# One transformer-style block: modulated norms, bidirectional linear recurrence, gated feed-forward

A Trainium2 kernel in Tile, and a series of changes to it. Each change is traced through the code, then its result is given.

`sweep1` walks a list of `rec`, `gate` and `z` jobs over four 512-token segments plus a 256-token context, building most of the modulation vectors, the normalised inputs, the convolved recurrence inputs and the forward scans; the last segment's backward scan is done there too. Each large matrix product takes operands split into high and low F32R parts, most of them through `mm3`, and is accumulated in one of seven PSUM banks of tag `ps`, then read out by the scalar or vector engine. Intermediate results go to DRAM tiles `d_g`, `d_hf`, `d_ab`, `d_rec`, `d_rg` and `d_x1`, or stay in SBUF through `self.rec`. `sweep2` walks the segments from last to first, finishing the backward scans in `back` beside the output projection, second norm and feed-forward matmuls. Dependences between accesses to a tile follow the order in which the code issues them, tags with a fixed `bufs` count recycle slots, and `table` chains most table activations in code order.

## The inputs

The reference program's inputs, by name, type and shape:

~~~text
x: float32 [1, 2048, 1024]
c: float32 [1, 1024]
ctx: float32 [1, 256, 1024]
c_ctx: float32 [1024]
mod_w: float32 [1, 1024, 6144]
mod_b: float32 [1, 6144]
norm_mix_g: float32 [1, 1024]
norm_ffn_g: float32 [1, 1024]
ffn_w_gu: float32 [1, 1024, 5632]
ffn_w_down: float32 [1, 2816, 1024]
lru_w_in: float32 [1, 1024, 2560]
lru_conv_w: float32 [1, 4, 1280]
lru_conv_b: float32 [1, 1280]
lru_gate_w: float32 [1, 2, 2, 10, 128, 128]
lru_gate_b: float32 [1, 2, 2, 1280]
lru_lambda: float32 [1, 2, 1280]
lru_w_out: float32 [1, 1280, 1024]
na_w_qkv: float32 [0, 1024, 3072]
na_q_norm_g: float32 [0, 64]
na_k_norm_g: float32 [0, 64]
na_rpb: float32 [0, 16, 15, 31]
na_w_o: float32 [0, 1024, 1024]
hg_w_in: float32 [0, 1024, 5120]
hg_lb_logits: float32 [1, 1024]
hg_norm_g: float32 [0, 128]
hg_w_o: float32 [0, 1024, 1024]
~~~

## The kernel

This version passes the check below.

~~~python
import concourse.bass as bass
import concourse.tile as tile
from concourse import mybir
from concourse.masks import make_identity
F32 = mybir.dt.float32
F32R = mybir.dt.float32r
I32 = mybir.dt.int32
AF = mybir.ActivationFunctionType
ALU = mybir.AluOpType
PSUM = bass.MemoryType.PSUM
P = 128
D = 1024
KD = D // P
R = 1280
NB = R // P
FF = 2816
NF = FF // P
T = 2048
C = 512
NC_ = T // C
TC = 256
EPS = 1e-6
LRU_C = 8.0
class ByTag:
    def __init__(self, pools, groups):
        self.pool = {t: p for p, g in zip(pools, groups) for t in g}
    def tile(self, shape, dtype, *, tag, **kw):
        return self.pool[tag].tile(shape, dtype, tag=tag, **kw)
class Trunk:
    def __init__(self, tc, io):
        self.tc, self.nc, self.io = tc, tc.nc, io
        self.last_table = None
    def table(self, ins):
        if self.last_table is not None:
            self.tc.add_manual_dep(
                ins.ins, self.last_table,
                mybir.DependencyInfo(mybir.DependencyClass.NoSync, mybir.DependencyReason.DATA),
                reason="order of activation tables")
        self.last_table = ins.ins.name
        return ins
    def act(self, out, in_, func, bias=0.0, scale=1.0):
        return self.table(self.nc.scalar.activation(out, in_, func, bias=bias, scale=scale))
    def split_w(self, raw, name, eng_h=None, eng_l=None):
        nc = self.nc
        n = raw.shape[-1]
        pool, b = (self.wp, 3) if n == 1024 else (self.te, 2)
        h = pool.tile([P, n], F32R, tag=f"wh{n}", name=f"wh_{name}", bufs=b)
        l = pool.tile([P, n], F32R, tag=f"wl{n}", name=f"wl_{name}", bufs=b)
        if eng_h == "v":
            nc.vector.tensor_copy(h, raw)
        else:
            nc.scalar.copy(h, raw)
        (eng_l or nc.vector).tensor_tensor(out=l, in0=raw, in1=h.bitcast(F32), op=ALU.subtract)
        return h, l
    def unit(self, src, name, **kw):
        n = src.shape[-1]
        pool, b = (self.wp, 3) if n == 1024 else (self.te, 1)
        with self.tc.high_priority(offset=self.w_off):
            raw = pool.tile([P, n], F32, tag=f"raw{n}", name=f"raw_{name}", bufs=b)
            self.nc.sync.dma_start(raw, src)
            return self.split_w(raw, name, **kw)
    def mm3(self, ps, w, x, first, last, shared=False):
        mm = self.nc.tensor.matmul
        mm(ps, w[0], x[0], start=first, stop=False, skip_group_check=shared)
        mm(ps, w[0], x[1], start=False, stop=False, skip_group_check=shared)
        mm(ps, w[1], x[0], start=False, stop=last, skip_group_check=shared)
    def bank(self, name, n=C):
        t = self.pp.tile([P, C], F32, tag="ps", name=name, bufs=7)
        return t[:, :n]
    def rstd_of(self, ss, name):
        nc = self.nc
        n = ss.shape[-1]
        sm = lambda s, dt=F32: self.sp.tile([P, n], dt, tag=f"rs_{s}{n}", name=f"{name}_{s}", bufs=2)
        m, y, q, sh = sm("m"), sm("y"), sm("q"), sm("i", I32)
        v = nc.vector
        v.tensor_scalar(out=m, in0=ss, scalar1=1.0 / D, scalar2=EPS, op0=ALU.mult, op1=ALU.add)
        v.tensor_scalar(out=sh, in0=m.bitcast(I32), scalar1=1, scalar2=None, op0=ALU.arith_shift_right)
        v.tensor_scalar(out=y.bitcast(I32), in0=sh, scalar1=-1, scalar2=0x5F3759DF, op0=ALU.mult, op1=ALU.add)
        for _ in range(3):
            v.tensor_tensor(out=q, in0=y, in1=y, op=ALU.mult)
            v.tensor_tensor(out=q, in0=q, in1=m, op=ALU.mult)
            v.tensor_scalar(out=q, in0=q, scalar1=-0.5, scalar2=1.5, op0=ALU.mult, op1=ALU.add)
            v.tensor_tensor(out=y, in0=y, in1=q, op=ALU.mult)
        return y
    def spread(self, y, name):
        nc = self.nc
        n = y.shape[-1]
        diag = self.sp.tile([P, n, P], F32, tag="diag", name=f"{name}_diag", bufs=1)
        nc.vector.tensor_tensor(
            out=diag, in0=self.ident.unsqueeze(1).broadcast_to((P, n, P)),
            in1=y.unsqueeze(2).broadcast_to((P, n, P)), op=ALU.mult)
        ps = self.bank(f"{name}_bc", n * P)
        nc.tensor.matmul(ps, self.ones, diag.rearrange("p n t -> p (n t)"), start=True, stop=True)
        return ps
    def bc_sbuf(self, ps, name):
        n = ps.shape[-1]
        bc = self.sp.tile([P, C], F32, tag="bc", name=f"bc{name}", bufs=2)[:, :n]
        self.nc.scalar.copy(bc, ps)
        return bc
    def constants(self):
        nc, cp, io = self.nc, self.cp, self.io
        self.ident = cp.tile([P, P], F32, name="ident")
        make_identity(nc, self.ident)
        self.ones = cp.tile([P, P], F32, name="ones")
        nc.vector.memset(self.ones, 1.0)
        def load(key, shape):
            t = cp.tile(list(shape), F32, name=f"c_{key}")
            nc.sync.dma_start(t, io[key])
            return t
        cc = load("cc", (P, KD, 2))
        self.mod_b = load("mod_b", (P, 48))
        self.g_mix = load("g_mix", (P, KD))
        self.g_ffn = load("g_ffn", (P, KD))
        self.sc = cp.tile([P, KD, 2], F32, name="silu_c")
        self.act(self.sc, cc, AF.Silu)
        self.mb1 = cp.tile([P, 48], F32, name="mod_b1")
        nc.vector.tensor_scalar_add(self.mb1, self.mod_b, 1.0)
    def constants_rest(self):
        nc, cp, io = self.nc, self.cp, self.io
        def load(key, shape):
            t = cp.tile(list(shape), F32, name=f"c_{key}")
            nc.sync.dma_start(t, io[key])
            return t
        self.conv_w = load("conv_w", (P, NB, 4))
        self.conv_b = load("conv_b", (P, NB))
        self.gate_b = load("gate_b", (P, 2, 2, NB))
        lam = load("lam", (P, 2 * NB))
        v = nc.vector
        t = lambda s: cp.tile([P, 2 * NB], F32, name=f"sp_{s}")
        m, e, z, z2, p = t("m"), t("e"), t("z"), t("z2"), t("p")
        v.tensor_scalar(out=m, in0=lam, scalar1=-1.0, scalar2=0.0, op0=ALU.mult, op1=ALU.max)
        v.tensor_scalar(out=e, in0=lam, scalar1=-1.0, scalar2=None, op0=ALU.mult)
        v.tensor_tensor(out=e, in0=e, in1=lam, op=ALU.min)
        self.act(e, e, AF.Exp)
        v.tensor_scalar_add(z2, e, 2.0)
        v.reciprocal(z2, z2)
        v.tensor_tensor(out=z, in0=e, in1=z2, op=ALU.mult)
        v.tensor_tensor(out=z2, in0=z, in1=z, op=ALU.mult)
        v.memset(p, 2.0 / 17)
        for k in range(15, 0, -2):
            v.tensor_tensor(out=p, in0=p, in1=z2, op=ALU.mult)
            v.tensor_scalar_add(p, p, 2.0 / k)
        v.tensor_tensor(out=p, in0=p, in1=z, op=ALU.mult)
        v.tensor_tensor(out=p, in0=p, in1=m, op=ALU.add)
        self.c_a = cp.tile([P, 2, NB], F32, name="c_a")
        self.c_t = cp.tile([P, 2, NB], F32, name="c_t")
        v.tensor_scalar_mul(self.c_a.rearrange("p d n -> p (d n)"), p, -LRU_C)
        v.tensor_scalar_mul(self.c_t.rearrange("p d n -> p (d n)"), p, 0.5 * LRU_C)
        self.state = cp.tile([P, 2, NB], F32, name="state")
        self.halo = cp.tile([P, NB, 4], F32, name="halo")
        self.edge = cp.tile([P, NB, 3, 2], F32, name="edge")
    def mod_first(self):
        nc = self.nc
        self.A = self.cp.tile([P, KD, 2], F32, name="A_mix")
        self.B = self.cp.tile([P, KD, 2], F32, name="B_mix")
        z = self.wp.tile([P, KD, P], F32, tag="raw1024", name="mod_z", bufs=3)
        nc.gpsimd.memset(z, 0.0)
        st = self.te.tile([P, KD, P], F32R, tag="xtok", name="mod_st", bufs=1)
        nc.vector.tensor_copy(z[:, :, 0:2], self.sc)
        nc.vector.tensor_copy(st, z)
        nc.vector.tensor_tensor(out=st[:, :, 2:4], in0=self.sc, in1=st[:, :, 0:2].bitcast(F32), op=ALU.subtract)
        sel = self.cp.tile([P, 2], F32, name="sel")
        nc.vector.tensor_tensor(out=sel, in0=self.ident[:, 0:2], in1=self.ident[:, 2:4], op=ALU.add)
        self.mod_st, self.sel = st, sel
    def mod_quarter(self, q):
        nc, st, sel = self.nc, self.mod_st, self.sel
        ps = self.bank(f"ps_mod{q}")
        for k in range(KD):
            raw = self.tp.tile([P, C], F32, tag="i", name=f"raw_modf{q}_{k}", bufs=self.ni)
            nc.sync.dma_start(raw, self.io["mod_f"][q, k])
            h = self.tp.tile([P, C], F32R, tag="a", name=f"wh_modf{q}_{k}", bufs=self.na)
            l = self.tp.tile([P, C], F32R, tag="a", name=f"wl_modf{q}_{k}", bufs=self.na)
            nc.scalar.copy(h, raw)
            nc.vector.tensor_tensor(out=l, in0=raw, in1=h.bitcast(F32), op=ALU.subtract)
            for w in (h, l):
                nc.tensor.matmul(ps, st[:, k, :], w, start=(k == 0 and w is h), stop=(k == KD - 1 and w is l))
        rows = self.tp.tile([P, C], F32, tag="g", name=f"mod_rows{q}", bufs=2)
        nc.scalar.copy(rows, ps)
        pc = self.pp.tile([P, C], F32, tag="st", name=f"ps_modc{q}", bufs=1)[:, :8].rearrange("p (i s) -> p i s", s=2)
        for i in range(4):
            nc.tensor.matmul(pc[:, i, :], rows[:, i * P : (i + 1) * P], sel,
                             start=(i == 0), stop=(i == 3), skip_group_check=True)
        kb, part = (q // 2) * 4, q % 2
        ks = slice(kb, kb + 4)
        wide = lambda t: t.unsqueeze(2).broadcast_to((P, 4, 2))
        if part == 0:
            nc.vector.tensor_tensor(out=self.B[:, ks, :], in0=pc, in1=wide(self.mod_b[:, ks]), op=ALU.add)
        else:
            nc.vector.tensor_tensor(out=self.A[:, ks, :], in0=pc, in1=wide(self.mb1[:, KD + kb : KD + kb + 4]),
                                    op=ALU.add)
            nc.vector.tensor_tensor(out=self.A[:, ks, :], in0=self.A[:, ks, :], in1=wide(self.g_mix[:, ks]),
                                    op=ALU.mult)
    def mod_rest(self, m):
        nc = self.nc
        if m == 2 * KD:
            self.modv = self.cp.tile([P, 32], F32, name="modv")
        raw = self.wp.tile([P, KD, P], F32, tag="raw1024", name=f"raw_mod{m}", bufs=3)
        nc.sync.dma_start(raw, self.io["mod_w"][m])
        acc = self.te.tile([P, P], F32, tag="macc", name=f"macc{m}", bufs=2)
        nc.vector.tensor_scalar_mul(acc, raw[:, 0, :], self.sc[:, 0, 0:1])
        for kk in range(1, KD):
            nc.vector.scalar_tensor_tensor(out=acc, in0=raw[:, kk, :], scalar=self.sc[:, kk, 0:1],
                                           in1=acc, op0=ALU.mult, op1=ALU.add)
        return lambda: self.mod_rest_sum(m, acc)
    def mod_rest_sum(self, m, acc):
        nc = self.nc
        ps = self.pp.tile([P, C], F32, tag="st", name=f"ps_modr{m}", bufs=1)[:, :1]
        nc.tensor.matmul(ps, acc, self.ones[:, :1], start=True, stop=True)
        j = m - 2 * KD
        nc.vector.tensor_scalar_add(self.modv[:, j : j + 1], ps, self.mod_b[:, m : m + 1])
        if m == 5 * KD - 1:
            self.A2 = self.cp.tile([P, KD], F32, name="A_ffn")
            nc.vector.scalar_tensor_tensor(out=self.A2, in0=self.modv[:, 16:24], scalar=1.0,
                                           in1=self.g_ffn, op0=ALU.add, op1=ALU.mult)
    def norm1_stats(self, seg):
        nc = self.nc
        n = C // P
        ss = self.sp.tile([P, n], F32, tag=f"ss{n}", name=f"ss{seg}", bufs=2)
        for j in range(n):
            t0 = seg * C + j * P
            xt = self.te.tile([P, D], F32, tag="xtok", name=f"xtok{seg}_{j}", bufs=1)
            nc.sync.dma_start(xt, self.io["x"][t0 : t0 + P])
            nc.scalar.activation(xt, xt, AF.Square, accum_out=ss[:, j : j + 1])
        return self.rstd_of(ss, f"rstd{seg}")
    def norm1_first(self, seg):
        nc = self.nc
        n = TC if seg < 0 else C
        src = self.io["ctx_t"] if seg < 0 else self.io["x_t"][seg]
        xs = []
        w = C // n
        for k in range(0, KD, w):
            if seg < 0:
                t = self.te.tile([P, w, n], F32, tag="u", name=f"xc{k}", bufs=self.nu)
            else:
                t = self.tp.tile([P, w, n], F32, tag="r", name=f"x0_{k}", bufs=self.nr)
            nc.sync.dma_start(t, src[:, k : k + w, :])
            xs += [t[:, j, :] for j in range(w)]
        acc = self.tp.tile([P, C], F32, tag="X", name=f"acc{seg}", bufs=2)[:, :n]
        for k in range(KD):
            sq = acc
            if k:
                sq = self.tp.tile([P, C], F32, tag="g", name=f"sq{seg}_{k}", bufs=2)[:, :n]
            nc.scalar.activation(sq, xs[k], AF.Square)
            if k:
                (nc.vector if seg < 0 else nc.gpsimd).tensor_tensor(out=acc, in0=acc, in1=sq, op=ALU.add)
        return acc, xs
    def norm1_sums(self, seg, acc):
        nc = self.nc
        n = acc.shape[-1] // P
        ps = self.bank(f"ss_ps{seg}", n)
        for j in range(n):
            nc.tensor.matmul(ps[:, j : j + 1], acc[:, j * P : (j + 1) * P], self.ones[:, :1],
                             start=(j == 0), stop=(j == n - 1), skip_group_check=True)
        return self.rstd_of(ps, f"rstd{seg}")
    def norm1_apply(self, seg, bc, xs=None, ks=range(KD)):
        nc = self.nc
        s = 1 if seg < 0 else 0
        n = TC if seg < 0 else C
        out = []
        for k in ks:
            if xs is None:
                xr = self.te.tile([P, C], F32, tag="xr", name=f"xr{seg}_{k}", bufs=3)
                nc.sync.dma_start(xr, self.io["x_t"][seg][:, k, :])
            else:
                xr = xs[k]
            nc.vector.scalar_tensor_tensor(out=xr, in0=xr, scalar=self.A[:, k, s : s + 1], in1=bc,
                                           op0=ALU.mult, op1=ALU.mult)
            if seg < 0:
                hl = self.hp.tile([P, 2, TC], F32R, tag="hx", name=f"hc{k}", bufs=self.nh)
                h, l = hl[:, 0, :], hl[:, 1, :]
            else:
                h = self.hp.tile([P, C], F32R, tag="hx", name=f"hh{seg}_{k}", bufs=self.nh)
                l = self.hp.tile([P, C], F32R, tag="hx", name=f"hl{seg}_{k}", bufs=self.nh)
            b = self.B[:, k, s : s + 1]
            nc.scalar.activation(h, xr, AF.Identity, bias=b, scale=1.0)
            nc.vector.scalar_tensor_tensor(out=l, in0=xr, scalar=b, in1=h.bitcast(F32),
                                           op0=ALU.add, op1=ALU.subtract)
            out.append((h, l))
        return out
    def slot(self, tag, seg, n, w, dt=F32):
        if seg >= 0:
            return self.te.tile([P, C + 2], dt, tag=tag, name=f"{tag}{seg}_{n}", bufs=self.nu)[:, :w]
        if n % 2 == 0:
            self.packed[tag] = self.te.tile([P, 2, TC], dt, tag=tag, name=f"{tag}c_{n}", bufs=self.nu)
        return self.packed[tag][:, n % 2]
    def gate_slot(self, tag, seg, n, d, w):
        bufs = dict(r=self.nr, i=self.ni, a=self.na)[tag]
        if seg >= 0:
            return self.tp.tile([P, C + 2], F32, tag=tag, name=f"{tag}{seg}_{n}_{d}", bufs=bufs)[:, :w]
        if d == 0:
            self.packed[tag] = self.tp.tile([P, 2, TC], F32, tag=tag, name=f"{tag}c_{n}", bufs=bufs)
        return self.packed[tag][:, d]
    def u_tiles(self, seg, n, w):
        return (self.slot("u", seg, n, w), self.slot("uh", seg, n, w, F32R), self.slot("ul", seg, n, w, F32R))
    def rec_unit(self, seg, n, w, hx):
        nc = self.nc
        L = TC if seg < 0 else C
        ps = self.bank(f"ps_rec{seg}_{n}", L)
        for k in range(KD):
            ws = slice(k * P, (k + 1) * P)
            self.mm3(ps, (w[0][:, ws], w[1][:, ws]), hx[k], k == 0, k == KD - 1)
        with self.tc.high_priority(offset=150):
            return self.conv(seg, n, ps, L)
    def conv(self, seg, n, ps, L):
        nc = self.nc
        X = self.tp.tile([P, C + 8], F32, tag="X", name=f"X{seg}_{n}", bufs=2)
        if seg <= 0:
            nc.gpsimd.memset(X[:, 0:4], 0.0)
        else:
            nc.gpsimd.tensor_copy(X[:, 0:4], self.halo[:, n, :])
        if seg < 0 or seg == NC_ - 1:
            nc.gpsimd.memset(X[:, 4 + L : 6 + L], 0.0)
        nc.scalar.copy(X[:, 4 : 4 + L], ps)
        if 0 <= seg < NC_ - 1:
            nc.gpsimd.tensor_copy(self.halo[:, n, :], X[:, C : C + 4])
        j0 = 2 if seg <= 0 else 0
        j1 = TC + 2 if seg < 0 else (C + 2 if seg == NC_ - 1 else C)
        w_ = j1 - j0
        u, uh, ul = self.u_tiles(seg, n, w_)
        nc.vector.tensor_scalar(out=u, in0=X[:, j0:j1], scalar1=self.conv_w[:, n, 0:1],
                                scalar2=self.conv_b[:, n : n + 1], op0=ALU.mult, op1=ALU.add)
        for i in range(1, 4):
            nc.vector.scalar_tensor_tensor(out=u, in0=X[:, j0 + i : j1 + i], scalar=self.conv_w[:, n, i : i + 1],
                                           in1=u, op0=ALU.mult, op1=ALU.add)
        nc.vector.tensor_copy(uh, u)
        nc.vector.tensor_tensor(out=ul, in0=u, in1=uh.bitcast(F32), op=ALU.subtract)
        start = 0 if seg <= 0 else seg * C - 2
        return dict(seg=seg, n=n, u=u, uh=uh, ul=ul, w=w_, start=start)
    def gate_unit(self, seg, n, w, hx, direct=False):
        nc = self.nc
        ps = self.bank(f"ps_gate{seg}_{n}")
        for k in range(KD):
            ws = slice(k * P, (k + 1) * P)
            self.mm3(ps, (w[0][:, ws], w[1][:, ws]), hx[k], k == 0, k == KD - 1)
        g = self.tp.tile([P, C], F32, tag="g", name=f"g{seg}_{n}", bufs=2)
        if direct:
            self.act(g, ps, AF.Gelu_apprx_tanh)
            return g
        nc.scalar.copy(g, ps)
        nc.sync.dma_start(self.d_g[n][:, seg * C : (seg + 1) * C], g)
    def z_unit(self, U, gw):
        nc = self.nc
        seg, w, n = U["seg"], U["w"], U["n"]
        U["dirs"] = (0,) if 0 <= seg < NC_ - 1 else (0, 1)
        cuts = [(0, w)] if w <= C else [(0, w - TC), (w - TC, w)]
        U["r"], U["i"] = [], []
        for d in range(2):
            r = self.gate_slot("r", seg, n, d, w)
            i = self.gate_slot("i", seg, n, d, w)
            U["r"].append(r)
            U["i"].append(i)
            for q, dst in ((1, i), (0, r)):
                ws = slice((2 * d + q) * P, (2 * d + q + 1) * P)
                wg = (gw[0][:, ws], gw[1][:, ws])
                for a, b in cuts:
                    ps = self.bank(f"ps_z{seg}_{n}_{d}{q}_{a}", b - a)
                    self.mm3(ps, wg, (U["uh"][:, a:b], U["ul"][:, a:b]), True, True)
                    self.act(dst[:, a:b], ps, AF.Sigmoid, bias=self.gate_b[:, d, q, n : n + 1])
            nc.gpsimd.tensor_tensor(out=i, in0=i, in1=U["u"], op=ALU.mult)
            s0 = U["start"]
            if d not in U["dirs"]:
                nc.sync.dma_start(self.d_ab[n][:, 0, s0 : s0 + w], r)
                nc.sync.dma_start(self.d_ab[n][:, 1, s0 : s0 + w], i)
            elif d == 1 and seg == NC_ - 1:
                nc.gpsimd.tensor_copy(self.edge[:, n, 0, :], r[:, 0:2])
                nc.gpsimd.tensor_copy(self.edge[:, n, 1, :], i[:, 0:2])
    def a_tables(self, units):
        for U in units:
            n = U["n"]
            U["a"] = []
            for d in U["dirs"]:
                a, r = self.gate_slot("a", U["seg"], n, d, U["w"]), U["r"][d]
                U["a"].append(a)
                self.act(a, r, AF.Exp, scale=self.c_a[:, d, n : n + 1])
                self.act(r, r, AF.Tanh, scale=self.c_t[:, d, n : n + 1])
        for U in units:
            for d in U["dirs"]:
                self.act(U["r"][d], U["r"][d], AF.Sqrt)
    def a_unit(self, U):
        nc = self.nc
        seg, n, w, s0 = U["seg"], U["n"], U["w"], U["start"]
        for d in U["dirs"]:
            a, r, i = U["a"][d], U["r"][d], U["i"][d]
            nc.vector.scalar_tensor_tensor(out=r, in0=a, scalar=1.0, in1=r, op0=ALU.add, op1=ALU.mult)
            nc.vector.tensor_tensor(out=r, in0=r, in1=i, op=ALU.mult)
            step = 1 - 2 * d
            nc.vector.tensor_tensor_scan(out=i[:, ::step], data0=a[:, ::step], data1=r[:, ::step],
                                         initial=0.0 if seg < 0 else self.state[:, d, n : n + 1],
                                         op0=ALU.mult, op1=ALU.add)
        h, hb = U["i"]
        if seg < NC_ - 1:
            nc.gpsimd.tensor_copy(self.state[:, 0, n : n + 1], h[:, w - 1 : w])
        if seg < 0:
            nc.gpsimd.tensor_copy(self.state[:, 1, n : n + 1], hb[:, 0:1])
        elif seg == NC_ - 1:
            nc.gpsimd.tensor_copy(self.edge[:, n, 2, :], h[:, 0:2])
            nc.gpsimd.tensor_copy(self.state[:, 1, n : n + 1], hb[:, 2:3])
            nc.vector.tensor_tensor(out=hb[:, 2:], in0=hb[:, 2:], in1=h[:, 2:], op=ALU.add)
            if n < NB - 4:
                nc.sync.dma_start(self.d_rec[n], hb[:, 2:])
            else:
                self.rec[n] = hb[:, 2:]
        else:
            nc.sync.dma_start(self.d_hf[n][:, s0 : s0 + w], h)
    def sweep1(self):
        nc, io = self.nc, self.io
        self.nu, self.nr, self.ni, self.na, self.nh = 5, 9, 9, 6, 24
        self.d_g = [self.dp.tile([P, T], F32, name=f"d_g{n}") for n in range(NB)]
        self.d_hf = [self.dp.tile([P, T], F32, name=f"d_hf{n}") for n in range(NB)]
        self.d_ab = [self.dp.tile([P, 2, T], F32, name=f"d_ab{n}") for n in range(NB)]
        self.d_rec = [self.dp.tile([P, C], F32, name=f"d_rec{n}") for n in range(NB)]
        self.d_rg = [self.dp.tile([P, NB, C], F32, name=f"d_rg{c}") for c in range(NC_)]
        self.d_x1 = [self.dp.tile([P, KD, C], F32, name=f"d_x1{c}") for c in range(NC_)]
        self.packed, self.rec = {}, {}
        self.constants()
        self.mod_first()
        acc, xs = {}, {}
        acc[-1], xs[-1] = self.norm1_first(-1)
        acc[0], xs[0] = self.norm1_first(0)
        self.mod_quarter(0)
        y = {s: self.norm1_sums(s, acc[s]) for s in (-1, 0)}
        self.mod_quarter(1)
        bc = {s: self.bc_sbuf(self.spread(y[s], f"n1_{s}"), f"n1_{s}") for s in (-1, 0)}
        low, high = range(KD // 2), range(KD // 2, KD)
        hx = {s: self.norm1_apply(s, bc[s], xs[s], low) for s in (-1, 0)}
        jobs = []
        ends = {}
        for p in range(NC_):
            sizes = [5, 5] if 0 < p < NC_ - 1 else [3, 3, 3, 1]
            ends[p] = [sum(sizes[: i + 1]) - 1 for i in range(len(sizes))]
            if p < NC_ - 1:
                for n in range(NB):
                    jobs.append(("rec", p, n))
                    if n:
                        jobs += [("gate", p, n - 1), ("z", p, n - 1)]
                jobs += [("gate", p, NB - 1), ("z", p, NB - 1)]
            else:
                jobs += [("rec", p, 0), ("rec", p, 1)]
                gates = 0
                for n in range(2, NB):
                    jobs += [("rec", p, n), ("z", p, n - 2)]
                    if n % 2 == 0:
                        jobs.append(("gate", p, gates))
                        gates += 1
                for n in (NB - 2, NB - 1):
                    jobs += [("gate", p, gates), ("z", p, n)]
                    gates += 1
                jobs += [("gate", p, n) for n in range(gates, NB)]
        work = [j for j in jobs if j[0] != "z"]
        W, ahead = {}, 0
        def fetch(upto):
            nonlocal ahead
            while ahead < len(work) and ahead <= upto:
                k, p, n = work[ahead]
                W[work[ahead]] = self.unit(io["w_rec" if k == "rec" else "w_gate"][n], f"{k}{p}_{n}",
                                           eng_h="v", eng_l=nc.gpsimd)
                ahead += 1
        self.w_off = 0
        fetch(1)
        self.mod_quarter(2)
        self.mod_quarter(3)
        for s in (-1, 0):
            hx[s] += self.norm1_apply(s, bc[s], xs[s], high)
        self.constants_rest()
        rest = list(range(2 * KD, 5 * KD))
        spans = (range(2, 9), range(1, 7), range(1, 7), range(0, 5))
        pend, sums = [], []
        y = None
        for job in jobs:
            kind, p, n = job
            self.w_off = 0 if job == jobs[0] else 200
            if kind != "z":
                fetch(work.index(job) + 2)
            if kind == "rec":
                w = W.pop(job)
                for s in ([-1, 0] if p == 0 else [p]):
                    pend.append(self.rec_unit(s, n, w, hx[s]))
                if p < NC_ - 1 and n == 5:
                    y = self.norm1_stats(p + 1)
                if p < NC_ - 1 and n == 8 + (p == 0):
                    b = self.bc_sbuf(self.spread(y, f"n1_{p + 1}"), f"n1_{p + 1}")
                    hx[p + 1] = self.norm1_apply(p + 1, b)
                for f in sums:
                    f()
                sums = []
                if n in spans[p]:
                    sums.append(self.mod_rest(rest.pop(0)))
            elif kind == "gate":
                direct = p == NC_ - 1 and n >= NB - 4
                g = self.gate_unit(p, n, W.pop(job), hx[p], direct)
                if direct:
                    self.rg_last(n, g)
            else:
                gw = self.unit(io["gate_w"][n], f"gw{p}_{n}", eng_h="v", eng_l=nc.gpsimd)
                units = [U for U in pend if (max(U["seg"], 0), U["n"]) == (p, n)]
                for U in units:
                    self.z_unit(U, gw)
                if n in ends[p]:
                    units = [U for U in pend if (max(U["seg"], 0), U["n"]) <= (p, n)]
                    pend = [U for U in pend if (max(U["seg"], 0), U["n"]) > (p, n)]
                    self.a_tables(units)
                    for U in units:
                        self.a_unit(U)
                if p == NC_ - 1 and n >= NB - 2:
                    for n2 in range(5) if n == NB - 2 else range(5, NB - 4):
                        g = self.te.tile([P, C + 2], F32, tag="u", name=f"g3_{n2}", bufs=self.nu)[:, :C]
                        nc.sync.dma_start(g, self.d_g[n2][:, (NC_ - 1) * C :])
                        self.act(g, g, AF.Gelu_apprx_tanh)
                        self.rg_last(n2, g)
    def temp(self, tags, key, name, two=False):
        tag, bufs = tags[key]
        return self.tp.tile([P, 2, C] if two else [P, C], F32, tag=tag, name=name, bufs=bufs)
    def back_load(self, c, n, tags):
        nc = self.nc
        end = C - 2 if c == NC_ - 2 else C
        cs = slice(c * C, c * C + end)
        t = {k: self.temp(tags, "ld", f"{k}{c}_{n}") for k in ("br", "bi", "bh", "bg")}
        srcs = (self.d_ab[n][:, 0], self.d_ab[n][:, 1], self.d_hf[n])
        for j, (k, src) in enumerate(zip(("br", "bi", "bh"), srcs)):
            nc.sync.dma_start(t[k][:, :end], src[:, cs])
            if end < C:
                nc.vector.tensor_copy(t[k][:, end:], self.edge[:, n, j, :])
        nc.sync.dma_start(t["bg"], self.d_g[n][:, c * C : (c + 1) * C])
        t["ba"] = self.temp(tags, "ld", f"ba{c}_{n}")
        return t
    def back(self, c, units, tags):
        nc = self.nc
        for n, t in units:
            self.act(t["bg"], t["bg"], AF.Gelu_apprx_tanh)
        for n, t in units:
            self.act(t["ba"], t["br"], AF.Exp, scale=self.c_a[:, 1, n : n + 1])
            self.act(t["br"], t["br"], AF.Tanh, scale=self.c_t[:, 1, n : n + 1])
        for n, t in units:
            self.act(t["br"], t["br"], AF.Sqrt)
        for n, t in units:
            a, r, i, hf, g = (t[k] for k in ("ba", "br", "bi", "bh", "bg"))
            nc.vector.scalar_tensor_tensor(out=r, in0=a, scalar=1.0, in1=r, op0=ALU.add, op1=ALU.mult)
            nc.vector.tensor_tensor(out=r, in0=r, in1=i, op=ALU.mult)
            st = self.state[:, 1, n : n + 1]
            nc.vector.tensor_tensor_scan(out=i[:, ::-1], data0=a[:, ::-1], data1=r[:, ::-1],
                                         initial=st, op0=ALU.mult, op1=ALU.add)
            if c > 0:
                nc.vector.tensor_copy(st, i[:, 0:1])
            nc.vector.tensor_tensor(out=hf, in0=hf, in1=i, op=ALU.add)
            nc.vector.tensor_tensor(out=hf, in0=hf, in1=g, op=ALU.mult)
            nc.sync.dma_start(self.d_rg[c][:, n, :], hf)
    def rg_last(self, n, g):
        nc = self.nc
        t = self.rec.get(n)
        if t is None:
            t = self.te.tile([P, C], F32, tag="xr", name=f"rec_{n}", bufs=3)
            nc.sync.dma_start(t, self.d_rec[n])
        nc.vector.tensor_tensor(out=g, in0=t, in1=g, op=ALU.mult)
        nc.sync.dma_start(self.d_rg[NC_ - 1][:, n, :], g)
    def rg_parts(self, c, tags):
        nc = self.nc
        rg = []
        for n in range(NB):
            raw = self.temp(tags, "rgr", f"rgr{c}_{n}")
            nc.sync.dma_start(raw, self.d_rg[c][:, n, :])
            if c == NC_ - 1:
                h, l = (self.ap_.tile([P, C], F32R, tag="act", name=f"rg{s}{c}_{n}", bufs=44) for s in "hl")
            else:
                h, l = (self.hp.tile([P, C], F32R, tag="h2", name=f"rg{s}{c}_{n}", bufs=20) for s in "hl")
            nc.scalar.copy(h, raw)
            nc.vector.tensor_tensor(out=l, in0=raw, in1=h.bitcast(F32), op=ALU.subtract)
            rg.append((h, l))
        return rg
    def x1_of(self, c, d, ps, ts, acc, tags):
        nc = self.nc
        n = ts.stop - ts.start
        x1 = self.temp(tags, "x1", f"x1_{c}_{d}_{ts.start}")[:, :n]
        nc.sync.dma_start(x1, self.io["x_t"][c][:, d, ts])
        nc.vector.scalar_tensor_tensor(out=x1, in0=ps, scalar=self.modv[:, d : d + 1], in1=x1,
                                       op0=ALU.mult, op1=ALU.add)
        nc.sync.dma_start(self.d_x1[c][:, d, ts], x1)
        self.square_sum(c, d, x1, acc, tags)
    def square_sum(self, c, d, x1, acc, tags):
        nc = self.nc
        n = x1.shape[-1]
        if d == 0:
            nc.scalar.activation(acc, x1, AF.Square)
        else:
            sq = self.temp(tags, "sq", f"sq{c}_{d}")[:, :n]
            nc.scalar.activation(sq, x1, AF.Square)
            nc.vector.tensor_tensor(out=acc, in0=acc, in1=sq, op=ALU.add)
    def bc_of(self, c, acc, name):
        nc = self.nc
        n = acc.shape[-1] // P
        ps = self.pp.tile([P, C], F32, tag="st", name=f"ss_ps{name}", bufs=1)[:, :n]
        for j in range(n):
            nc.tensor.matmul(ps[:, j : j + 1], acc[:, j * P : (j + 1) * P], self.ones[:, :1],
                             start=(j == 0), stop=(j == n - 1), skip_group_check=True)
        y = self.rstd_of(ps, f"rstd2_{name}")
        bps = self.spread(y, f"n2_{name}")
        return self.bc_sbuf(bps, name)
    def w_out(self, c, rg, tags):
        acc = self.temp(tags, "acc", f"acc{c}")
        for dg in range(2):
            ps = [self.bank(f"ps_wo{c}_{dg}{i}") for i in range(4)]
            for np_ in range(NB // 2):
                w = self.unit(self.io["w_out"][dg, np_], f"wo{c}_{dg}{np_}")
                for i in range(4):
                    for j in range(2):
                        n = 2 * np_ + j
                        ws = slice(j * C + i * P, j * C + (i + 1) * P)
                        self.mm3(ps[i], (w[0][:, ws], w[1][:, ws]), rg[n], n == 0, n == NB - 1)
            for i in range(4):
                self.x1_of(c, 4 * dg + i, ps[i], slice(0, C), acc, tags)
        return acc
    def w_out_halves(self, c, rg, tags, beside):
        nc = self.nc
        H = C // 2
        both = self.temp(tags, "acc", f"acc{c}")
        for t in range(2):
            ts = slice(t * H, (t + 1) * H)
            acc = both[:, ts]
            ps = [self.bank(f"ps_wo{c}_{t}{i}") for i in range(4)]
            for np_ in range(NB // 2):
                ws2 = [self.unit(self.io["w_out"][dg, np_], f"wo{c}_{t}{dg}{np_}") for dg in range(2)]
                for d in range(KD):
                    for j in range(2):
                        n = 2 * np_ + j
                        w = ws2[d // 4]
                        ws = slice(j * C + (d % 4) * P, j * C + (d % 4 + 1) * P)
                        self.mm3(ps[d // 2][:, (d % 2) * H : (d % 2 + 1) * H], (w[0][:, ws], w[1][:, ws]),
                                 (rg[n][0][:, ts], rg[n][1][:, ts]), n == 0 and d % 2 == 0,
                                 n == NB - 1 and d % 2 == 1, shared=True)
                beside(t, np_)
            for i in range(KD // 2):
                two = self.temp(tags, "x1", f"x1_{c}_{i}_{t}")[:, :].rearrange("p (d t) -> p d t", d=2)
                nc.sync.dma_start(two, self.io["x_t"][c][:, 2 * i : 2 * i + 2, ts])
                for e in range(2):
                    d, x1 = 2 * i + e, two[:, e, :]
                    nc.vector.scalar_tensor_tensor(out=x1, in0=ps[i][:, e * H : (e + 1) * H],
                                                   scalar=self.modv[:, d : d + 1], in1=x1,
                                                   op0=ALU.mult, op1=ALU.add)
                    self.square_sum(c, d, x1, acc, tags)
                nc.sync.dma_start(self.d_x1[c][:, 2 * i : 2 * i + 2, ts], two)
            yield acc
    def norm2(self, c, k, h, l, ts, bc):
        nc = self.nc
        n = ts.stop - ts.start
        x1 = self.tp.tile([P, C], F32, tag="x1", name=f"x1n_{c}_{k}_{ts.start}", bufs=self.nx)[:, :n]
        nc.sync.dma_start(x1, self.d_x1[c][:, k, ts])
        nc.vector.scalar_tensor_tensor(out=x1, in0=x1, scalar=self.A2[:, k : k + 1], in1=bc,
                                       op0=ALU.mult, op1=ALU.mult)
        b = self.modv[:, 8 + k : 9 + k]
        nc.scalar.activation(h[:, ts], x1, AF.Identity, bias=b, scale=1.0)
        nc.vector.scalar_tensor_tensor(out=l[:, ts], in0=x1, scalar=b, in1=h[:, ts].bitcast(F32),
                                       op0=ALU.add, op1=ALU.subtract)
    def h2_tiles(self, c, k):
        return tuple(self.hp.tile([P, C], F32R, tag="h2", name=f"h2{s}{c}_{k}", bufs=20) for s in "hl")
    def up_mm(self, c, f, ab, ps, h2, t=None):
        w = self.unit(self.io["gu"][f, ab], f"gu{c}_{f}_{ab}_{t}")
        ts = slice(0, C) if t is None else slice(t * C // 2, (t + 1) * C // 2)
        for k in range(KD):
            ws = slice(k * P, (k + 1) * P)
            self.mm3(ps[:, ts], (w[0][:, ws], w[1][:, ws]), (h2[k][0][:, ts], h2[k][1][:, ts]),
                     k == 0 and t != 1, k == KD - 1 and t != 0, shared=t is not None)
    def up_act(self, c, f, ps):
        nc = self.nc
        s = self.tp.tile([P, C], F32, tag="silu", name=f"silu{c}_{f}", bufs=2)
        self.act(s, ps[0], AF.Silu)
        nc.vector.tensor_tensor(out=s, in0=ps[1], in1=s, op=ALU.mult)
        h = self.ap_.tile([P, C], F32R, tag="act", name=f"ah{c}_{f}", bufs=44)
        l = self.ap_.tile([P, C], F32R, tag="act", name=f"al{c}_{f}", bufs=44)
        nc.scalar.copy(h, s)
        nc.vector.tensor_tensor(out=l, in0=s, in1=h.bitcast(F32), op=ALU.subtract)
        return h, l
    def ffn_up(self, c, h2, after, second_half=None):
        out, split = [], 0
        if second_half:
            split = 3
            ps = [[self.bank(f"ps_gu{c}_{f}_{ab}") for ab in range(2)] for f in range(split)]
            for t in range(2):
                for f in range(split):
                    for ab in range(2):
                        self.up_mm(c, f, ab, ps[f][ab], h2, t)
                    if (t, f) == (0, 1):
                        second_half()
            out = [self.up_act(c, f, ps[f]) for f in range(split)]
        for f in range(split, NF):
            ps = [self.bank(f"ps_gu{c}_{f}_{ab}") for ab in range(2)]
            for ab in range(2):
                self.up_mm(c, f, ab, ps[ab], h2)
            out.append(self.up_act(c, f, ps))
            after(f)
        return out
    def ffn_down(self, c, a, after=None):
        nc, io = self.nc, self.io
        for dg in range(2):
            ps = [self.bank(f"ps_dn{c}_{dg}{i}") for i in range(4)]
            for fp in range(NF // 2):
                w = self.unit(io["down"][dg, fp], f"dn{c}_{dg}{fp}")
                for i in range(4):
                    for j in range(2):
                        f = 2 * fp + j
                        ws = slice(j * C + i * P, j * C + (i + 1) * P)
                        self.mm3(ps[i], (w[0][:, ws], w[1][:, ws]), a[f], f == 0, f == NF - 1)
                if after:
                    after(dg, fp)
            for i in range(4):
                d = 4 * dg + i
                x1 = self.tp.tile([P, C], F32, tag="x1", name=f"x1o_{c}_{d}", bufs=self.nx)
                nc.sync.dma_start(x1, self.d_x1[c][:, d, :])
                nc.vector.scalar_tensor_tensor(out=x1, in0=ps[i], scalar=self.modv[:, 24 + d : 25 + d], in1=x1,
                                               op0=ALU.mult, op1=ALU.add)
                nc.sync.dma_start(io["out"][c][:, d, :], x1)
    def sweep2(self):
        self.nx = 3
        T2 = dict(ld=("ld", 10), rgr=("ld", 10), x1=("x1", self.nx), sq=("silu", 2),
                  acc=("acc", 1))
        top = NC_ - 1
        sums, loads = [], {}
        h2 = [self.h2_tiles(top, k) for k in range(KD)]
        H = C // 2
        half = []
        def beside_out(t, np_):
            if t == 1 and np_ == 1:
                half.append(self.bc_of(top, half[0], f"{top}_0"))
            if t == 1 and np_ >= 2:
                for k in range(3 * (np_ - 2), min(3 * (np_ - 1), KD)):
                    self.norm2(top, k, *h2[k], slice(0, H), half[1])
        for acc in self.w_out_halves(top, self.rg_parts(top, T2), T2, beside_out):
            half.append(acc)
        acc1 = half[-1]
        def second_half():
            bc1 = self.bc_of(top, acc1, f"{top}_1")
            for k in range(KD):
                self.norm2(top, k, *h2[k], slice(H, C), bc1)
        for c in range(top, -1, -1):
            def beside_up(f, c=c):
                for g in sums:
                    g()
                sums.clear()
                if c == top and 12 <= f < 12 + KD:
                    sums.append(self.mod_rest(5 * KD + f - 12))
                if c == top:
                    for n in range(NB):
                        if f == 4 + n * 9 // 5:
                            self.back(c - 1, [(n, loads.pop(n))], T2)
                        if f == 3 + n * 9 // 5:
                            loads[n] = self.back_load(c - 1, n, T2)
            a = self.ffn_up(c, h2, beside_up, second_half if c == top else None)
            if c > 0:
                acc = self.w_out(c - 1, self.rg_parts(c - 1, T2), T2)
                h2, bc = [], []
            def beside_down(dg, fp, c=c):
                if c > 1:
                    s = dg * (NF // 2) + fp
                    for m in range(5):
                        if s == 4 * m + 3:
                            self.back(c - 2, [(n, loads.pop(n)) for n in (2 * m, 2 * m + 1)], T2)
                        if s == 4 * m + 1:
                            for n in (2 * m, 2 * m + 1):
                                loads[n] = self.back_load(c - 2, n, T2)
                if c > 0 and dg == 0 and fp == 2:
                    bc.append(self.bc_of(c - 1, acc, f"{c - 1}"))
                if c > 0 and dg == 0 and 3 <= fp < 3 + KD:
                    k = fp - 3
                    h2.append(self.h2_tiles(c - 1, k))
                    self.norm2(c - 1, k, *h2[k], slice(0, C), bc[0])
            self.ffn_down(c, a, beside_down)
    def run(self):
        tc = self.tc
        with (
            tc.tile_pool(name="cp", bufs=1) as self.cp,
            tc.tile_pool(name="sp", bufs=2) as self.sp,
            tc.tile_pool(name="dp", bufs=1, space=bass.MemoryType.DRAM) as self.dp,
            tc.tile_pool(name="pp", bufs=1, space=PSUM) as self.pp,
            tc.tile_pool(name="wp", bufs=3) as self.wp,
        ):
            with (
                tc.tile_pool(name="s1a", bufs=1) as pa,
                tc.tile_pool(name="s1b", bufs=1) as pb,
                tc.tile_pool(name="s1c", bufs=1) as pc,
                tc.tile_pool(name="s1d", bufs=1) as pd,
            ):
                groups = (("raw512", "wh512", "wl512", "macc", "xtok", "uh", "ul", "X", "u"), ("hx",), ("r", "a"),
                          ("i", "xr", "g"))
                self.te = self.tp = self.hp = ByTag((pa, pb, pc, pd), groups)
                self.sweep1()
            with (
                tc.tile_pool(name="t2", bufs=1, reuse_waits="tile") as self.tp,
                tc.tile_pool(name="act", bufs=1, reuse_waits="tile") as self.ap_,
                tc.tile_pool(name="h2", bufs=1, reuse_waits="tile") as self.hp,
            ):
                self.te = self.tp
                self.sweep2()
def kernel(**inputs):
    import numpy as np
    import concourse.bacc as _bacc
    from concourse.bass_utils import run_bass_kernel_spmd as _run
    v = {k: np.asarray(a) for k, a in inputs.items()}
    x = v["x"][0]
    cols = lambda a: a.reshape(-1, P).T
    tm = lambda a, n: a.reshape(-1, n, KD, P).transpose(0, 3, 2, 1)
    wcol = lambda a: a.reshape(KD, P, -1, P).transpose(2, 1, 0, 3).reshape(-1, P, KD * P)
    w_in = v["lru_w_in"][0]
    gu = v["ffn_w_gu"][0]
    def wrow(a):
        m = a.shape[0] // P
        return a.reshape(m // 2, 2, P, 2, C).transpose(3, 0, 2, 1, 4).reshape(2, m // 2, P, 2 * C)
    arrays = {
        "x": x,
        "ctx": v["ctx"][0],
        "x_t": tm(x, C),
        "ctx_t": tm(v["ctx"][0], TC)[0],
        "cc": np.stack([cols(v["c"][0]), cols(v["c_ctx"])], axis=2),
        "mod_f": v["mod_w"][0][:, : 2 * D].reshape(KD, P, 2, 2, C).transpose(3, 2, 0, 1, 4).reshape(4, KD, P, C),
        "mod_w": wcol(v["mod_w"][0]).reshape(48, P, KD, P),
        "mod_b": cols(v["mod_b"][0]),
        "g_mix": cols(v["norm_mix_g"][0]),
        "g_ffn": cols(v["norm_ffn_g"][0]),
        "w_gate": wcol(w_in[:, :R]),
        "w_rec": wcol(w_in[:, R:]),
        "gate_w": v["lru_gate_w"][0].transpose(2, 3, 0, 1, 4).reshape(NB, P, 4 * P),
        "conv_w": v["lru_conv_w"][0].reshape(4, NB, P).transpose(2, 1, 0),
        "conv_b": cols(v["lru_conv_b"][0]),
        "gate_b": v["lru_gate_b"][0].reshape(2, 2, NB, P).transpose(3, 0, 1, 2),
        "lam": cols(v["lru_lambda"][0].reshape(-1)),
        "w_out": wrow(v["lru_w_out"][0]),
        "gu": np.stack([wcol(gu[:, :FF]), wcol(gu[:, FF:])], axis=1),
        "down": wrow(v["ffn_w_down"][0]),
    }
    arrays = {k: np.ascontiguousarray(a) for k, a in arrays.items()}
    nc = _bacc.Bacc("TRN2", target_bir_lowering=False, num_devices=1)
    io = {k: nc.dram_tensor(f"in_{k}", a.shape, F32, kind="ExternalInput").ap() for k, a in arrays.items()}
    io["out"] = nc.dram_tensor("out_t", (NC_, P, KD, C), F32, kind="ExternalOutput").ap()
    with tile.TileContext(nc, schedule_with_timeline_sim=True) as tc:
        Trunk(tc, io).run()
    r = _run(nc, [{f"in_{k}": a for k, a in arrays.items()}], core_ids=[0])
    out = r.results[0]["out_t"]
    return np.ascontiguousarray(out.transpose(0, 3, 2, 1).reshape(1, T, D))
~~~

## The check

Each version is built for the chip and then run in the instruction-level simulator with its race detector on. The run must end, and the outputs must be finite and agree with the reference within bounds. A version can fail by a data race (a PSUM bank conflict among them), a semaphore race, a deadlock, NaN or inf, wrong values, a read of memory that it has not written, or a refusal by the build. The simulator fills memory that was never written with NaN and refuses most reads of bytes that still belong to an earlier tile. Tile gives a tile its slot at its first write; tiles of one tag take their slots in the order in which the code first writes them, while other ready work may be reordered; a deadlock over slots is found when the kernel is built.

## Change 1, to the kernel above

~~~diff
--- before.py
+++ after.py
@@ -168,10 +168,10 @@
         for k in range(KD):
             raw = self.tp.tile([P, C], F32, tag="i", name=f"raw_modf{q}_{k}", bufs=self.ni)
             nc.sync.dma_start(raw, self.io["mod_f"][q, k])
-            h = self.tp.tile([P, C], F32R, tag="a", name=f"wh_modf{q}_{k}", bufs=self.na)
-            l = self.tp.tile([P, C], F32R, tag="a", name=f"wl_modf{q}_{k}", bufs=self.na)
+            h = self.te.tile([P, C], F32R, tag="uh", name=f"wh_modf{q}_{k}", bufs=self.nu)
+            l = self.te.tile([P, C], F32R, tag="ul", name=f"wl_modf{q}_{k}", bufs=self.nu)
             nc.scalar.copy(h, raw)
-            nc.vector.tensor_tensor(out=l, in0=raw, in1=h.bitcast(F32), op=ALU.subtract)
+            (nc.gpsimd if q and k % 2 else nc.vector).tensor_tensor(out=l, in0=raw, in1=h.bitcast(F32), op=ALU.subtract)
             for w in (h, l):
                 nc.tensor.matmul(ps, st[:, k, :], w, start=(k == 0 and w is h), stop=(k == KD - 1 and w is l))
         rows = self.tp.tile([P, C], F32, tag="g", name=f"mod_rows{q}", bufs=2)
@@ -342,19 +342,24 @@
         nc = self.nc
         seg, w, n = U["seg"], U["w"], U["n"]
         U["dirs"] = (0,) if 0 <= seg < NC_ - 1 else (0, 1)
-        cuts = [(0, w)] if w <= C else [(0, w - TC), (w - TC, w)]
+        H = TC + 2
         U["r"], U["i"] = [], []
         for d in range(2):
             r = self.gate_slot("r", seg, n, d, w)
             i = self.gate_slot("i", seg, n, d, w)
             U["r"].append(r)
             U["i"].append(i)
+            both = self.bank(f"ps_z{seg}_{n}_{d}t") if w > C else None
             for q, dst in ((1, i), (0, r)):
                 ws = slice((2 * d + q) * P, (2 * d + q + 1) * P)
                 wg = (gw[0][:, ws], gw[1][:, ws])
-                for a, b in cuts:
-                    ps = self.bank(f"ps_z{seg}_{n}_{d}{q}_{a}", b - a)
-                    self.mm3(ps, wg, (U["uh"][:, a:b], U["ul"][:, a:b]), True, True)
+                for a, b in [(0, w)] if w <= C else [(0, H), (H, w)]:
+                    if a == 0:
+                        ps = self.bank(f"ps_z{seg}_{n}_{d}{q}", b - a)
+                        self.mm3(ps, wg, (U["uh"][:, a:b], U["ul"][:, a:b]), True, True)
+                    else:
+                        ps = both[:, (1 - q) * TC : (2 - q) * TC]
+                        self.mm3(ps, wg, (U["uh"][:, a:b], U["ul"][:, a:b]), q == 1, q == 0, shared=True)
                     self.act(dst[:, a:b], ps, AF.Sigmoid, bias=self.gate_b[:, d, q, n : n + 1])
             nc.gpsimd.tensor_tensor(out=i, in0=i, in1=U["u"], op=ALU.mult)
             s0 = U["start"]
@@ -422,11 +427,10 @@
         self.mod_quarter(1)
         bc = {s: self.bc_sbuf(self.spread(y[s], f"n1_{s}"), f"n1_{s}") for s in (-1, 0)}
         low, high = range(KD // 2), range(KD // 2, KD)
-        hx = {s: self.norm1_apply(s, bc[s], xs[s], low) for s in (-1, 0)}
         jobs = []
         ends = {}
         for p in range(NC_):
-            sizes = [5, 5] if 0 < p < NC_ - 1 else [3, 3, 3, 1]
+            sizes = [5, 5] if 0 < p < NC_ - 1 else [3, 3, 2, 2]
             ends[p] = [sum(sizes[: i + 1]) - 1 for i in range(len(sizes))]
             if p < NC_ - 1:
                 for n in range(NB):
@@ -436,16 +440,18 @@
                 jobs += [("gate", p, NB - 1), ("z", p, NB - 1)]
             else:
                 jobs += [("rec", p, 0), ("rec", p, 1)]
-                gates = 0
+                gates = iter(range(NB))
+                gate = lambda: jobs.append(("gate", p, next(gates)))
                 for n in range(2, NB):
-                    jobs += [("rec", p, n), ("z", p, n - 2)]
-                    if n % 2 == 0:
-                        jobs.append(("gate", p, gates))
-                        gates += 1
-                for n in (NB - 2, NB - 1):
-                    jobs += [("gate", p, gates), ("z", p, n)]
-                    gates += 1
-                jobs += [("gate", p, n) for n in range(gates, NB)]
+                    jobs.append(("rec", p, n))
+                    if n % 2:
+                        gate()
+                    jobs.append(("z", p, n - 2))
+                gate()
+                gate()
+                jobs += [("z", p, NB - 2), ("z", p, NB - 1)]
+                for n in gates:
+                    jobs.append(("gate", p, n))
         work = [j for j in jobs if j[0] != "z"]
         W, ahead = {}, 0
         def fetch(upto):
@@ -459,6 +465,7 @@
         fetch(1)
         self.mod_quarter(2)
         self.mod_quarter(3)
+        hx = {s: self.norm1_apply(s, bc[s], xs[s], low) for s in (-1, 0)}
         for s in (-1, 0):
             hx[s] += self.norm1_apply(s, bc[s], xs[s], high)
         self.constants_rest()
@@ -502,7 +509,7 @@
                     for U in units:
                         self.a_unit(U)
                 if p == NC_ - 1 and n >= NB - 2:
-                    for n2 in range(5) if n == NB - 2 else range(5, NB - 4):
+                    for n2 in range(4) if n == NB - 2 else range(4, NB - 4):
                         g = self.te.tile([P, C + 2], F32, tag="u", name=f"g3_{n2}", bufs=self.nu)[:, :C]
                         nc.sync.dma_start(g, self.d_g[n2][:, (NC_ - 1) * C :])
                         self.act(g, g, AF.Gelu_apprx_tanh)
~~~

The change moves the `mod_quarter` weights to tags `uh` and `ul`, pairs two `z_unit` tails in one bank, delays the low half of `norm1_apply`, and reorders the last segment's jobs. Two things are to be checked: whether each half of `both` holds only its own sum when `Sigmoid` reads it, and whether `d_g`, `d_rec` and `self.rec` are filled before the `g3_` loads and `rg_last` use them.

`both` exists only for w = 514, where H = 258 leaves tails of 256 columns. The q = 1 tail starts a group in columns 0 to 255; the q = 0 tail uses columns 256 to 511 with `first` false. The Trainium skill, page "PSUM — Partial Sum Buffer", states that a starting matmul clears the written bits of its whole 2 KiB bank and that a later one overwrites where the bit is clear. The q = 0 tail thus overwrites its half, adds twice, and never addresses the other half, which its `Sigmoid` has already read.

Sizes `[3, 3, 2, 2]` end at `z` jobs 2, 5, 7 and 9. `d_rec[0]` to `d_rec[5]` are stored by job 5, `self.rec[6]` and `[7]` at 7, `[8]` and `[9]` at 9. Gates 0 to 5 all precede `z` job 8, so the `g3_` loads at jobs 8 and 9 find `d_g` stored. Gates 6 to 9 follow job 9.

The delayed `low` call is the only one: each block of `xs` is scaled once, and 24 tiles fill the 24 `hx` slots.

Verdict: it passes the check.

Result: the version passed the check.

## Change 2, to the kernel above

~~~diff
--- before.py
+++ after.py
@@ -436,16 +436,18 @@
                 jobs += [("gate", p, NB - 1), ("z", p, NB - 1)]
             else:
                 jobs += [("rec", p, 0), ("rec", p, 1)]
-                gates = 0
+                gates = iter(range(NB))
+                gate = lambda: jobs.append(("gate", p, next(gates)))
                 for n in range(2, NB):
-                    jobs += [("rec", p, n), ("z", p, n - 2)]
-                    if n % 2 == 0:
-                        jobs.append(("gate", p, gates))
-                        gates += 1
-                for n in (NB - 2, NB - 1):
-                    jobs += [("gate", p, gates), ("z", p, n)]
-                    gates += 1
-                jobs += [("gate", p, n) for n in range(gates, NB)]
+                    jobs.append(("rec", p, n))
+                    if n % 2:
+                        gate()
+                    jobs.append(("z", p, n - 2))
+                for _ in range(3):
+                    gate()
+                jobs += [("z", p, NB - 2), ("z", p, NB - 1)]
+                for n in gates:
+                    jobs.append(("gate", p, n))
         work = [j for j in jobs if j[0] != "z"]
         W, ahead = {}, 0
         def fetch(upto):
~~~

The change reorders the last segment's jobs, placing gates at odd `n` before the `z` job and three more gates before the last two `z` jobs. Two things are to be checked: whether `d_g[n2]` holds its last segment before each `g3_` load, and whether `self.rec` has its entry for every `direct` gate when `rg_last` looks it up.

The new list for the last segment puts gates 0, 1, 2 and 3 after `rec` 3, 5, 7 and 9, then gates 4, 5 and 6, then `z` jobs 8 and 9, then gates 7, 8 and 9. The `g3_` loop runs n2 = 0 to 4 at `z` job 8 and n2 = 5 at `z` job 9. Gates 0 to 5 have by then issued their stores to `d_g`, so each `g3_` load follows its writer.

`sizes` is still `[3, 3, 3, 1]` for this segment, so `ends[p]` is 2, 5, 8, 9, and `a_unit` for unit 6 runs at `z` job 8. Gate 6 is `direct`, because 6 >= `NB - 4`, and now comes before that job. At its `rg_last(6, g)`, `self.rec.get(n)` gives `None`.

The fallback loads `self.d_rec[n]` into an `xr` tile. For n = 6 `a_unit` takes the branch `self.rec[n] = hb[:, 2:]`, since `n < NB - 4` is false, so `d_rec[6]` is never written. The load reads 128 by 512 values of the simulator's NaN.

Verdict: it produces NaN or inf.

Result: the version produced NaN or inf.

~~~text
NonfiniteError: d_rec6_117 has 65536 nan elements, 100%
~~~

## Change 3, to the kernel above

~~~diff
--- before.py
+++ after.py
@@ -486,7 +486,7 @@
                 if n in spans[p]:
                     sums.append(self.mod_rest(rest.pop(0)))
             elif kind == "gate":
-                direct = p == NC_ - 1 and n >= NB - 4
+                direct = p == NC_ - 1 and n >= NB - 3
                 g = self.gate_unit(p, n, W.pop(job), hx[p], direct)
                 if direct:
                     self.rg_last(n, g)
@@ -502,7 +502,7 @@
                     for U in units:
                         self.a_unit(U)
                 if p == NC_ - 1 and n >= NB - 2:
-                    for n2 in range(5) if n == NB - 2 else range(5, NB - 4):
+                    for n2 in range(5) if n == NB - 2 else range(5, NB - 3):
                         g = self.te.tile([P, C + 2], F32, tag="u", name=f"g3_{n2}", bufs=self.nu)[:, :C]
                         nc.sync.dma_start(g, self.d_g[n2][:, (NC_ - 1) * C :])
                         self.act(g, g, AF.Gelu_apprx_tanh)
~~~

The change sends the last segment's gate 6 through `d_g` instead of the `direct` path and extends the second `g3_` loop to `NB - 3`. Two things are to be checked: whether `rg_last` finds the recurrence result for unit 6 where `a_unit` left it, and whether `gate_unit` has written the last segment of `d_g[6]` before the `g3_6` load reads it.

`sizes` for the last segment is `[3, 3, 3, 1]`, so `ends[p]` is 2, 5, 8, 9 and `a_unit` for unit 6 runs at `z` job 8. There `n < NB - 4` is false, and `self.rec[n] = hb[:, 2:]` keeps the result in SBUF. The `g3_6` pass belongs to the second loop, `range(5, NB - 3)`, at `z` job 9. Its `rg_last(6, g)` finds `self.rec[6]`, so that place holds.

Gate jobs of this segment come in this order: gates 0 to 3 after `rec` 2, 4, 6 and 8, then gate 4, `z` 8, gate 5, `z` 9, and then gates 6 to 9. `z` job 9 now issues the loads for n2 = 5 and 6. Gate 5 has stored `d_g[5]`, but gate 6 is the job after this one.

Segments 0 to 2 filled only columns 0 to 1535 of `d_g[6]`. The load takes `self.d_g[n2][:, (NC_ - 1) * C :]`, columns 1536 to 2047, and a load cannot wait for a store issued after it. It reads 128 by 512 values never written, NaN in the simulator.

Verdict: it produces NaN or inf.

Result: the version produced NaN or inf.

~~~text
NonfiniteError: d_g6_87 has 65536 nan elements, 100%
~~~

## Change 4, to the kernel above

~~~diff
--- before.py
+++ after.py
@@ -194,7 +194,7 @@
         nc = self.nc
         if m == 2 * KD:
             self.modv = self.cp.tile([P, 32], F32, name="modv")
-        raw = self.wp.tile([P, KD, P], F32, tag="raw1024", name=f"raw_mod{m}", bufs=3)
+        raw = self.wp.tile([P, KD, P], F32, tag="raw1024", name=f"raw_mod{m}", bufs=4)
         nc.sync.dma_start(raw, self.io["mod_w"][m])
         acc = self.te.tile([P, P], F32, tag="macc", name=f"macc{m}", bufs=2)
         nc.vector.tensor_scalar_mul(acc, raw[:, 0, :], self.sc[:, 0, 0:1])
@@ -486,7 +486,7 @@
                 if n in spans[p]:
                     sums.append(self.mod_rest(rest.pop(0)))
             elif kind == "gate":
-                direct = p == NC_ - 1 and n >= NB - 4
+                direct = p == NC_ - 1 and n >= NB - 3
                 g = self.gate_unit(p, n, W.pop(job), hx[p], direct)
                 if direct:
                     self.rg_last(n, g)
~~~

The change raises the `bufs` of the `raw1024` tile in `mod_rest` from 3 to 4 and raises the `direct` threshold from `NB - 4` to `NB - 3`. Two things are to be checked: whether the `tile` calls for tag `raw1024` give a consistent slot count, and whether every slice of `d_rg[NC_ - 1]` is written before `rg_parts` reads it.

`mod_first` opens tag `raw1024` in `wp` with `bufs=3` for `mod_z`, and `unit` passes 3 for every 1024-column source, so `fetch(1)` agrees with it. `mod_rest` now passes `bufs=4` for the same tag. All tiles of a tag in a pool share one set of slots, so a different count contradicts the earlier calls.

The jobs of segment 0 begin `rec` 0, `rec` 1, `gate` 0, `z` 0, `rec` 2. `spans[0]` is `range(2, 9)`, so `sums.append(self.mod_rest(rest.pop(0)))` is first reached at `rec` 2, with m = 16. Its `self.wp.tile(...)` asks for 4 slots of a tag that has 3, and the build refuses the kernel there.

The second place holds another fault. With `n >= NB - 3` the direct gates are 7, 8 and 9, while the `g3_` loops cover 0 to 5, so `rg_last` never writes slice 6 of `d_rg[NC_ - 1]`, which `rg_parts` loads. That fault needs a kernel that runs; the slot count stops the build while segment 0 is still being traced, so it is met first.

Verdict: the build refuses it.

Result: the version was refused by the build.

~~~text
AssertionError: In a pool, same tags must have the same bufs, align_bytes and offset, but bufs 4 != 3 or align_bytes 32 != 32 or offset None != None for raw1024
  line 832, in kernel: Trunk(tc, io).run()
  line 783, in run: self.sweep1()
  line 487, in sweep1: sums.append(self.mod_rest(rest.pop(0)))
  line 197, in mod_rest: raw = self.wp.tile([P, KD, P], F32, tag="raw1024", name=f"raw_mod{m}", bufs=4)
~~~

## Change 5, on top of change 1

~~~diff
--- before.py
+++ after.py
@@ -350,6 +350,7 @@
             U["r"].append(r)
             U["i"].append(i)
             both = self.bank(f"ps_z{seg}_{n}_{d}t") if w > C else None
+            parts = []
             for q, dst in ((1, i), (0, r)):
                 ws = slice((2 * d + q) * P, (2 * d + q + 1) * P)
                 wg = (gw[0][:, ws], gw[1][:, ws])
@@ -360,7 +361,9 @@
                     else:
                         ps = both[:, (1 - q) * TC : (2 - q) * TC]
                         self.mm3(ps, wg, (U["uh"][:, a:b], U["ul"][:, a:b]), q == 1, q == 0, shared=True)
-                    self.act(dst[:, a:b], ps, AF.Sigmoid, bias=self.gate_b[:, d, q, n : n + 1])
+                    parts.append((dst[:, a:b], ps, q))
+            for dst, ps, q in parts:
+                self.act(dst, ps, AF.Sigmoid, bias=self.gate_b[:, d, q, n : n + 1])
             nc.gpsimd.tensor_tensor(out=i, in0=i, in1=U["u"], op=ALU.mult)
             s0 = U["start"]
             if d not in U["dirs"]:
@@ -447,8 +450,8 @@
                     if n % 2:
                         gate()
                     jobs.append(("z", p, n - 2))
-                gate()
-                gate()
+                for _ in range(3):
+                    gate()
                 jobs += [("z", p, NB - 2), ("z", p, NB - 1)]
                 for n in gates:
                     jobs.append(("gate", p, n))
@@ -508,8 +511,8 @@
                     self.a_tables(units)
                     for U in units:
                         self.a_unit(U)
-                if p == NC_ - 1 and n >= NB - 2:
-                    for n2 in range(4) if n == NB - 2 else range(4, NB - 4):
+                if p == NC_ - 1 and n in (7, 9):
+                    for n2 in range(5) if n == 7 else range(5, NB - 4):
                         g = self.te.tile([P, C + 2], F32, tag="u", name=f"g3_{n2}", bufs=self.nu)[:, :C]
                         nc.sync.dma_start(g, self.d_g[n2][:, (NC_ - 1) * C :])
                         self.act(g, g, AF.Gelu_apprx_tanh)
~~~

The change issues each direction's `Sigmoid` calls after all its matmuls, places three gates before the last two `z` jobs, and runs the first `g3_` loop, over five units, at `z` job 7. Two things are to be checked: whether `self.rec[6]` is set before gate 6 calls `rg_last`, and whether each `d_g[n2]` holds its last segment when its `g3_` load is issued.

`ends[p]` for the last segment is 2, 5, 7, 9 in the version it starts from, so `a_unit` for units 6 and 7 runs at `z` job 7 and sets `self.rec[6]`, `n < NB - 4` being false. The three calls of `gate()` put gates 4, 5 and 6 after that job. Gate 6 is `direct`, and its `rg_last(6, g)` finds the entry.

The jobs before `z` job 7 hold four gates: gate 0 after `rec` 3, gate 1 after `rec` 5, gate 2 after `rec` 7 and gate 3 after `rec` 9. The condition `n in (7, 9)` runs the loop over `range(5)` inside `z` job 7, so n2 goes from 0 to 4. `d_g[0]` to `d_g[3]` hold their last segment by then, but gate 4 is the next job.

The `g3_4` load of `self.d_g[n2][:, (NC_ - 1) * C :]` is thus issued before `gate_unit` stores those columns, and nothing makes a load wait for a later store. Earlier segments filled only columns 0 to 1535. The 512 columns read are unwritten, NaN in the simulator.

Verdict: it produces NaN or inf.

Result: the version produced NaN or inf.

~~~text
NonfiniteError: d_g4_85 has 65536 nan elements, 100%
~~~
